# A change to a kernel

A Trainium2 kernel in raw Bass. Each change is traced through the code before it is run; then its result is given, and at the end why.

## The inputs

From the reference program:

~~~python
D_MODEL = 1024
BATCH = 1
SEQ = 1024
DEPTH = 1
DEC_BATCH = 1
DEC_SEQ = 512
PAST_LEN = 128
MIX_WIDTH = D_MODEL
POOL_WIDTH = MIX_WIDTH // 2
HG_WIDTH = MIX_WIDTH - POOL_WIDTH
POOL_WINDOWS = (2, 4, 8, 16)
POOL_GROUPS = len(POOL_WINDOWS)
POOL_GROUP_DIM = POOL_WIDTH // POOL_GROUPS
HG_EXPAND = 128
HG_HEADS = HG_WIDTH // HG_EXPAND
HG_DK = HG_EXPAND
HG_DV = HG_WIDTH // HG_HEADS
CHUNK = 16
IN_COLS = POOL_WIDTH + 5 * HG_WIDTH
N_GROUPS = 4
EXPERTS_PER_GROUP = 8
N_EXPERTS = N_GROUPS * EXPERTS_PER_GROUP
TOP_K = 2
D_EXPERT = D_MODEL // 2
EXPERT_BLOCK = 128
EPS = 1e-6
kernel_name = 'hybrid_pool_hgrn2_hiermoe_encoder'
_drawn_inputs = setup_inputs
def setup_inputs(seed: int = 0) -> dict:
    key = jax.random.key(seed)
    ks = jax.random.split(key, 20)
    def nrm(k, shape, scale):
        return jax.random.normal(k, shape, jnp.float32) * scale
    return {
        'x_prompt': nrm(ks[0], (BATCH, SEQ, D_MODEL), 1.0),
        'x_sample': nrm(ks[1], (DEC_BATCH, DEC_SEQ, D_MODEL), 1.0),
        'w_in': nrm(ks[2], (DEPTH, D_MODEL, IN_COLS), D_MODEL ** -0.5),
        'w_out': nrm(ks[3], (DEPTH, MIX_WIDTH, D_MODEL), MIX_WIDTH ** -0.5),
        'pool_w': nrm(ks[4], (DEPTH, POOL_GROUPS, POOL_GROUP_DIM, POOL_GROUP_DIM), POOL_GROUP_DIM ** -0.5),
        'pool_scale': 1.0 + nrm(ks[5], (DEPTH, POOL_WIDTH), 0.02),
        'hg_lb_fwd': nrm(ks[6], (DEPTH + 1, HG_WIDTH), 0.5),
        'hg_lb_bwd': nrm(ks[7], (DEPTH + 1, HG_WIDTH), 0.5),
        'hg_norm_gain': 1.0 + nrm(ks[8], (DEPTH, HG_DV), 0.02),
        'norm_mix': 1.0 + nrm(ks[9], (DEPTH, D_MODEL), 0.02),
        'norm_ffn': 1.0 + nrm(ks[10], (DEPTH, D_MODEL), 0.02),
        'router_group_w': nrm(ks[11], (DEPTH, D_MODEL, N_GROUPS), D_MODEL ** -0.5),
        'router_group_b': nrm(ks[12], (DEPTH, N_GROUPS), 0.01),
        'router_expert_w': nrm(ks[13], (DEPTH, D_MODEL, N_EXPERTS), D_MODEL ** -0.5),
        'router_expert_b': nrm(ks[14], (DEPTH, N_EXPERTS), 0.01),
        'expert_w1': nrm(ks[15], (DEPTH, N_EXPERTS, D_MODEL, D_EXPERT), D_MODEL ** -0.5),
        'expert_w3': nrm(ks[16], (DEPTH, N_EXPERTS, D_MODEL, D_EXPERT), D_MODEL ** -0.5),
        'expert_w2': nrm(ks[17], (DEPTH, N_EXPERTS, D_EXPERT, D_MODEL), D_EXPERT ** -0.5),
        'norm_final': 1.0 + nrm(ks[18], (D_MODEL,), 0.02),
    }
def setup_inputs(seed=0):
    import zlib
    import numpy as np
    out = dict(_drawn_inputs(seed))
    spreads = {}
    factors = {'pool_scale': 8.324,
     'hg_norm_gain': 11.744,
     'router_group_b': 15.991,
     'router_expert_b': 16.537,
     'norm_final': 8.404,
     'norm_ffn': 3.816}
    for name, (base, spread) in spreads.items():
        noise = np.random.default_rng([zlib.crc32(name.encode()), seed]).standard_normal(out[name].shape)
        drawn = base * np.exp(spread * noise) if base else spread * noise
        out[name] = jnp.asarray(drawn.astype(out[name].dtype))
    for name, factor in factors.items():
        out[name] = (out[name] * factor).astype(out[name].dtype)
    return out
~~~

## The kernel

This version passes the check below. Parts that the changes do not touch are left out, as marked.

~~~python
import concourse.bass as bass
from concourse import mybir
from contextlib import ExitStack
P = 128
D = 1024
KT = D // P
T_PROMPT, T_SAMPLE = 1024, 512
T = T_PROMPT + T_SAMPLE
NT = T // P
GT = 512
NG = T // GT
BG = GT // P
HEADS = 4
SUB = 32
NSUB = P // SUB
# ... lines 16 to 24 left out
POOL_W = T + 4 * PAD
EPS = 1e-6
FWD, BWD = 0, 1
# ... lines 28 to 33 left out
PK = POOLS + HEADS - 2
# ... lines 35 to 37 left out
N_GROUPS, PER_GROUP = 4, 8
NE = N_GROUPS * PER_GROUP
NLOG = N_GROUPS + NE
FE = 512
FT = FE // P
MAX_BLOCKS = (2 * T + NE * (P - 1)) // P
MIN_BLOCKS = 2 * T // P
BLOCK_COLUMNS = MAX_BLOCKS + 2
# ... lines 46 to 53 left out
def trunk_program(nc, x_all, w_in, w_out, pool_w, cols, rows, inv_count, router_w,
                  w1, w3, w2, out):
    f32, i32, u32 = mybir.dt.float32, mybir.dt.int32, mybir.dt.uint32
# ... lines 57 to 66 left out
    def sb(stack, name, shape, dt=f32):
        return stack.enter_context(nc.sbuf_tensor(name, shape, dt))
    with always:
        def sem(name):
            return always.enter_context(nc.semaphore(name))
        bank = [always.enter_context(nc.psum_tensor(f"bank{i}", [P, 512], f32)) for i in range(8)]
# ... lines 73 to 80 left out
        early = sb(always, "early", [P, 4 * POOL_W])
        class Region:
            def __init__(self, tensor):
                self.tensor, self.at = tensor, 0
            def take(self, *dims):
                n = 1
                for d in dims:
                    n *= d
                names = "abcd"[:len(dims)]
                flat = self.tensor[:, self.at:self.at + n]
                self.at += n
                if len(dims) == 1:
                    return flat
                return flat.rearrange(f"p ({' '.join(names)}) -> p {' '.join(names)}",
                                      **{c: d for c, d in zip(names[1:], dims[1:])})
        nT = Region(wide).take(KT, T)
        wsec = Region(mid).take(SECTIONS, KT, P)
        in_early = Region(early).take(4, POOL_W)
        xin = in_early[:, 0:2, 0:D]
        xs = in_early[:, 2:4, 0:D]
        ptok, pwin, pinv = in_early[:, 0, :], [in_early[:, 1, :], in_early[:, 2, :]], in_early[:, 3, :]
        wfirst = Region(early).take(PK, D)
        region = Region(mid)
        mixp = region.take(2, PK, P)
        xp = region.take(2, D)
        mixt = region.take(2, KT - PK, P)
        region = Region(wide)
        wrest = region.take(KT - PK, D)
        x1t = region.take(2, D)
        xnt = region.take(2, D)
        xres = region.take(2, D)
        assert region.at >= 2 * FT * D
        rowc = region.take(R_N)
        rw = region.take(KT, NLOG)
        xnT = region.take(KT, P)
        logits = region.take(NT, NLOG)
        w2t = Region(wide).take(2, FT, D)
# ... lines 118 to 123 stand in the diff
        ogate = sb(mixing, "ogate", [P, NG, GT])
        keep = sb(mixing, "keep", [P, GT])
        logf = sb(mixing, "logf", [P, GT])
        cum = sb(mixing, "cum", [P, GT])
        dist = sb(mixing, "dist", [P, GT])
        exq = sb(mixing, "exq", [P, GT])
        exk = sb(mixing, "exk", [P, GT])
        LW = NSUB * (P + SUB)
        lev = [sb(mixing, f"lev{d}", [P, BG, LW]) for d in (FWD, BWD)]
        small = sb(mixing, "small", [P, BG, 9])
        smalle = sb(mixing, "smalle", [P, 2, BG, 9])
        qs = sb(mixing, "qs", [P, GT])
        qint = sb(mixing, "qint", [P, GT])
        kst = sb(mixing, "kst", [P, GT])
        ktok = sb(mixing, "ktok", [P, BG, P])
        vtok = sb(mixing, "vtok", [P, NT, P])
        scT = [sb(mixing, f"scT{d}", [P, BG, P]) for d in (FWD, BWD)]
        state = sb(mixing, "state", [P, BG + 1, P])
        obwd = sb(mixing, "obwd", [P, T])
        osum = sb(mixing, "osum", [P, GT])
        osq = sb(mixing, "osq", [P, GT])
        rms = sb(mixing, "rms", [P, GT])
        mixst = sb(mixing, "mixst", [P, NG, GT])
        scan_mask = sb(mixing, "scan_mask", [P, GT])
# ... lines 148 to 152 left out
        wpool = sb(mixing, "wpool", [P, POOLS, P])
        zeros = sb(mixing, "zeros", [P, D])
        pooled = rin[:, :, :, :].rearrange("p a b c -> p (a b c)")[:, 0:POOL_W]
        mixing.pop_all().close()
        experts, blockwise = ExitStack(), ExitStack()
        wup = sb(experts, "wup", [P, 2, 2, KT, FE])
        w1t, w3t = wup[:, :, 0, :, :], wup[:, :, 1, :, :]
        final = wup[:, :, :, :, :].rearrange("p s w k n -> p (s w k n)")[:, 0:NT * D].rearrange(
            "p (t d) -> p t d", d=D)
        gate = sb(experts, "gate", [P, NT, 2])
        token_of = sb(experts, "token_of", [P, BLOCK_COLUMNS], i32)
        gate_of = sb(experts, "gate_of", [P, BLOCK_COLUMNS])
        expert_of = sb(experts, "expert_of", [P, BLOCK_COLUMNS], i32)
        blocks_over = sb(experts, "blocks_over", [P, 1], i32)
        group_rank = sb(blockwise, "group_rank", [P, N_GROUPS])
        expert_rank = sb(blockwise, "expert_rank", [P, NE])
        token_id = sb(blockwise, "token_id", [P, NT])
        row_id = sb(blockwise, "row_id", [P, 1])
        lane = sb(blockwise, "lane", [P, P])
        before = sb(blockwise, "before", [P, P])
        masked = sb(blockwise, "masked", [P, NT, NE])
        pick = [sb(blockwise, f"pick{j}", [P, NT, NE]) for j in range(2)]
        work = sb(blockwise, "work", [P, NT, NE])
        slots = sb(blockwise, "slots", [P, NT, NE])
# ... lines 177 to 182 stand in the diff
        bsum = sb(blockwise, "bsum", [P, BLOCK_COLUMNS])
# ... lines 184 to 192 stand in the diff
        xgT = sb(blockwise, "xgT", [P, KT, P])
        sil = sb(blockwise, "sil", [P, FE])
        hid = sb(blockwise, "hid", [P, FE])
        hidT = sb(blockwise, "hidT", [P, FT, P])
        junk = sb(blockwise, "junk", [P, D])
        fss = sb(blockwise, "fss", [P, 3, NT])
        blockwise.pop_all().close()
        experts.pop_all().close()
        consts_ready = sem("consts_ready")
        cols_loaded = sem("cols_loaded")
        x_loaded = [sem(f"x_loaded{s}") for s in range(2)]
        tails_zeroed = sem("tails_zeroed")
        rms_ready = sem("rms_ready")
        rstd_ready = sem("rstd_ready")
        xs_ready = sem("xs_ready")
        xs2_ready = sem("xs2_ready")
        xT_ready = sem("xT_ready")
        nT_ready = sem("nT_ready")
        w_loaded = [sem(f"w_loaded{s}") for s in range(SECTIONS)]
        gemm_done = sem("gemm_done")
        usig_ready = sem("usig_ready")
        act_units = sem("act_units")
        dve_units = sem("dve_units")
        u_stored = [sem(f"u_stored{s}") for s in range(3)]
# ... lines 217 to 243 left out
        mix_stored = [sem(f"mix_stored{s}") for s in range(NG)]
        wout_loaded = sem("wout_loaded")
        wrest_loaded = sem("wrest_loaded")
        mixp_loaded = [sem(f"mixp_loaded{s}") for s in range(2)]
        xp_loaded = [sem(f"xp_loaded{s}") for s in range(2)]
        part_done = sem("part_done")
        part_ready = sem("part_ready")
        part_stored = [sem(f"part_stored{s}") for s in range(3)]
        mixt_loaded = [sem(f"mixt_loaded{s}") for s in range(2)]
        xres_loaded = [sem(f"xres_loaded{s}") for s in range(2)]
        wo_ready = sem("wo_ready")
        x1_ready = sem("x1_ready")
        rms2_ready = sem("rms2_ready")
        xn_ready = sem("xn_ready")
        x1_stored = [sem(f"x1_stored{s}") for s in range(2)]
        xn_stored = [sem(f"xn_stored{s}") for s in range(2)]
        xnT_ready = sem("xnT_ready")
        xnT_copied = sem("xnT_copied")
        router_ready = sem("router_ready")
        logits_ready = sem("logits_ready")
        ranks_ready = sem("ranks_ready")
        gexp_ready = sem("gexp_ready")
        gexp_done = sem("gexp_done")
        picks_ready = sem("picks_ready")
        count_ready = sem("count_ready")
# ... lines 269 to 275 stand in the diff
        pool_turn = sem("pool_turn")
        xg_loaded = [sem(f"xg_loaded{s}") for s in range(2)]
        w1_loaded = [sem(f"w1_loaded{s}") for s in range(2)]
        w3_loaded = [sem(f"w3_loaded{s}") for s in range(2)]
        w2_loaded = [sem(f"w2_loaded{s}") for s in range(2)]
        xgT_ready = sem("xgT_ready")
        xgT_copied = sem("xgT_copied")
        h1_ready = sem("h1_ready")
        h3_ready = sem("h3_ready")
        sil_ready = sem("sil_ready")
        hid_ready = sem("hid_ready")
        hidT_ready = sem("hidT_ready")
        hidT_copied = sem("hidT_copied")
        y_ready = sem("y_ready")
        y_copied = sem("y_copied")
        y_added = [sem(f"y_added{s}") for s in range(2)]
        final_loaded = [sem(f"final_loaded{i}") for i in range(NT // 2)]
        rms3_ready = sem("rms3_ready")
        gain_ready = sem("gain_ready")
        out_ready = sem("out_ready")
        out_stored = sem("out_stored")
        dve_step = sem("dve_step")
        act_step = sem("act_step")
        pool_step = sem("pool_step")
        PROJ = bank[0:3]
        TK, TV, KV, SC, OUT = bank[3:8]
        XT = bank[3:5]
        MS = TV
        CONSTS = 10
        def ge(eng, s, value):
            if not isinstance(value, int) or value > 0:
                eng.wait_ge(s, value)
# ... lines 308 to 312 left out
            def link(self, ins):
                ins.then_inc(self.sem, 1)
                self.n += 1
                self.eng.wait_ge(self.sem, self.value())
# ... lines 317 to 346 left out
        def _(sp):
# ... lines 348 to 365 left out
            for c in range(POOLS):
                ge(sp, pooled_ready, c)
# ... lines 368 to 373 left out
            def load_part(t):
                ge(sp, part_ready, 2 * t - 2)
# ... lines 376 to 382 left out
            def recurrence_loads(h):
# ... lines 384 to 391 left out
                for n, (d, g) in enumerate(STEPS):
# ... lines 393 to 395 left out
                    ge(sp, kT_ready, h * NS + (n - 1))
# ... lines 397 to 400 left out
                    if d == BWD:
                        gg = NG - 1 - g
                        ge(sp, mix_ready, h * NG + (gg + 1 - NG))
# ... lines 404 to 454 left out
            def load_expert(b, s):
                e = sp.value_load(expert_of[0:1, ds(b, 1)], min_val=0, max_val=NE - 1)
# ... lines 457 to 486 left out
        def _(pool):
# ... lines 488 to 508 left out
            def store_unit(h, u):
                s, (sec, g) = u % 3, divmod(u, NG)
# ... lines 511 to 525 left out
            def store_part(v):
                t, half = divmod(v, 2)
# ... lines 528 to 547 left out
                    if more:
                        store_unit(h + 1, BEFORE + PER_STEP * n + 1)
                    elif n + 1 < NS:
                        store_part(PARTS_PER_STEP * n + 4)
                        store_part(PARTS_PER_STEP * n + 5)
                pool.wait_ge(mix_ready, h * NG + NG)
                store_mix(h * P + POOLS * P, NG - 1)
            recurrence_stores(0)
            with pool.Fori(1, HEADS - 1) as h:
                recurrence_stores(h)
            recurrence_stores(HEADS - 1)
            for g in range(NG):
                pool.wait_ge(mix_stored[g], 16 * (POOLS + HEADS))
            pool.wait_ge(tails_zeroed, 32)
            pool.iota(group_rank[:, :], pattern=[[-1, N_GROUPS]], base=N_GROUPS, channel_multiplier=0,
                      allow_small_or_imprecise_dtypes=True)
            pool.iota(expert_rank[:, :], pattern=[[-1, NE]], base=NE, channel_multiplier=0,
                      allow_small_or_imprecise_dtypes=True)
            pool.iota(token_id[:, :], pattern=[[P, NT]], base=-T, channel_multiplier=1,
                      allow_small_or_imprecise_dtypes=True)
            pool.iota(lane[:, :], pattern=[[1, P]], base=0, channel_multiplier=0,
                      allow_small_or_imprecise_dtypes=True)
            pool.iota(row_id[:, :], pattern=[[0, 1]], base=0, channel_multiplier=1,
                      allow_small_or_imprecise_dtypes=True)
            pool.affine_select(out=before[:, :], in_=ones[:, :], compare_op=ALU.is_gt, fill=0.0,
# ... lines 573 to 580 stand in the diff
                pool.wait_ge(xn_stored[s], 8 * NT)
                pool.wait_ge(x1_stored[s], 8 * NT)
            used = pool.value_load(blocks_over[0:1, 0:1], min_val=0, max_val=MAX_BLOCKS - MIN_BLOCKS) + MIN_BLOCKS
            def gather_rows(b, s):
                pool.wait_ge(gidx_ready, b + 1)
                pool.sem_inc(pool_turn, 1)
                pool.indirect_dma_start(out=xg[:, s, :], out_offset=None, in_=xn_dram[:, :],
                                        in_offset=bass.IndirectOffsetOnAxis(ap=gidx[:, s:s + 1], axis=0)
                                        ).then_inc(xg_loaded[s], 16)
            def add_outputs(b, s):
                pool.wait_ge(y_copied, 2 * b + 2)
                if not static(b, 0):
                    pool.wait_ge(y_added[1 - s], 8 * b + (8 * s))
                pool.sem_inc(pool_turn, 1)
                pool.indirect_dma_start(out=x1_dram[:, :],
                                        out_offset=bass.IndirectOffsetOnAxis(ap=sidx[:, s:s + 1], axis=0),
                                        in_=yst[:, s, :], in_offset=None, compute_op=ALU.add
                                        ).then_inc(y_added[s], 16)
            for b in range(3):
                gather_rows(b, b % 2)
            gather_rows(3, 1)
            add_outputs(0, 0)
            gather_rows(4, 0)
            add_outputs(1, 1)
            with pool.Fori(1, (MAX_BLOCKS - 1) // 2) as i:
# ... lines 606 to 616 left out
        def _(act):
# ... lines 618 to 620 left out
            def normalise(t, s, i):
                act.wait_ge(x_loaded[s], i * 16 + 16)
                ge(act, xT_ready, 2 * t - 2)
# ... lines 624 to 641 left out
            def pool_outputs(c):
                for g in range(NG):
                    act.wait_ge(py_ready, c * NG + g + 1)
                    ge(act, mix_stored[g], 16 * c)
                    act.activation(mixst[:, g, :], bank[3 + g][:, :], ACT.Copy,
                                   scale=colc[:, C_SCALE + c:C_SCALE + c + 1]).then_inc(pmix_ready, 1)
            def gate_unit(h, u):
                act.wait_ge(gemm_done, unit_number(h, u + 1))
                if by_dve(u):
                    ge(act, dve_units, h * (2 * NG) + (sum(by_dve(v) for v in range(u)) + POOL_UNITS))
                    act.activation(usig[:, :], PROJ[u % 3][:, :], ACT.Sigmoid).then_inc(usig_ready, 1)
                else:
                    ge(act, u_stored[u % 3], h * (16 * SECTIONS) + 16 * (u // 3))
                    act.activation(ustage[:, u % 3, :], PROJ[u % 3][:, :],
                                   ACT.Copy if u // NG == VAL else ACT.Sigmoid).then_inc(act_units, 1)
            def log_forget(h, n):
# ... lines 658 to 661 left out
                ge(act, dist_ready, h * NS + n)
# ... lines 663 to 679 left out
            def inverse_rms(h, k):
                act.wait_ge(ms_ready, h * NG + (k + 1))
                ge(act, mix_ready, h * NG + k)
# ... lines 683 to 731 left out
            def copy_xnT(t):
                for half in range(2):
                    act.wait_ge(xnT_ready, 2 * t + (half + 1))
                    act.activation(xnT[:, half * KT // 2:(half + 1) * KT // 2, :],
                                   bank[4 + half][:, :].rearrange("p (k c) -> p k c", c=P),
# ... lines 737 to 759 left out
            def copy_xgT(b):
                for half in range(2):
                    act.wait_ge(xgT_ready, 2 * b + (half + 1))
                    act.activation(xgT[:, half * KT // 2:(half + 1) * KT // 2, :],
                                   bank[half][:, :].rearrange("p (k c) -> p k c", c=P),
                                   ACT.Copy).then_inc(xgT_copied, 1)
            def expert_block(b, s):
                act.wait_ge(h1_ready, b + 1)
                ge(act, hid_ready, b)
                act.activation(sil[:, :], bank[2][:, :], ACT.Silu).then_inc(sil_ready, 1)
# ... lines 770 to 786 left out
        def _(dve):
# ... lines 788 to 791 left out
            def scale_tile(t, s):
# ... lines 793 to 795 left out
                dve.tensor_scalar(xs[:, s, D // 2:D], xin[:, s, D // 2:D], rstd[:, s:s + 1], None,
                                  ALU.mult).then_inc(xs2_ready, 1)
            def into_nT(t):
                for half in range(2):
                    k0 = half * KT // 2
                    dve.wait_ge(xT_ready, 2 * t + half + 1)
                    dve.tensor_tensor(nT[:, k0:k0 + KT // 2, ds(t * P, P)],
                                      XT[half][:, :].rearrange("p (k c) -> p k c", c=P),
                                      colc[:, C_MIX + k0:C_MIX + k0 + KT // 2].unsqueeze(2)
                                      .to_broadcast([P, KT // 2, P]), ALU.mult).then_inc(nT_ready, 1)
# ... lines 806 to 818 left out
            link(dve.tensor_tensor(lbx[:, :, :], lbw[:, :, 0, :], lbw[:, :, 1, :], ALU.add))
            link(dve.reciprocal(lbx[:, :, :], lbx[:, :, :]))
            for d in (FWD, BWD):
                link(dve.tensor_tensor(lbs[:, :, 3 * d], lbw[:, d, 0, :], lbx[:, d, :], ALU.mult))
                link(dve.tensor_scalar(lbs[:, :, 3 * d + 1], lbs[:, :, 3 * d], -1.0, 1.0, ALU.mult, ALU.add))
                link(dve.tensor_scalar(lbs[:, :, 3 * d + 2], lbs[:, :, 3 * d], -1.0, None, ALU.add))
# ... lines 825 to 827 left out
            def pool_group(c):
# ... lines 829 to 834 left out
                ge(dve, py_ready, c * NG)
                a, b, lo, hi = ptok, pwin[0], 0, POOL_W
                for i in range(c + 1):
                    back, ahead = (1, 0) if i == 0 else (1 << (i - 1), 1 << (i - 1))
                    lo, hi = lo + back, hi - ahead
                    link(dve.tensor_tensor(b[:, lo:hi], a[:, lo - back:hi - back], a[:, lo + ahead:hi + ahead],
                                           ALU.add))
# ... lines 842 to 844 left out
                link(dve.tensor_tensor(a[:, span], a[:, span], pinv[:, span], ALU.mult))
                dve.tensor_tensor(pooled[:, span], a[:, span], ptok[:, span], ALU.subtract).then_inc(pooled_ready, 1)
                dve.wait_ge(pooled_ready, c + 1)
            def silu_unit(h, u):
                if not by_dve(u):
                    return
                ge(dve, u_stored[u % 3], h * (16 * SECTIONS) + 16 * (u // 3))
                dve.wait_ge(usig_ready, h * (2 * NG) + sum(by_dve(v) for v in range(u + 1)))
                dve.tensor_tensor(ustage[:, u % 3, :], usig[:, :], PROJ[u % 3][:, :],
                                  ALU.mult).then_inc(dve_units, 1)
# ... lines 855 to 858 left out
            def exponents(h, n):
# ... lines 860 to 864 left out
                dve.tensor_scalar(keep[:, :], rin[:, n % 2, 1, :], lbcur[:, 3 * d + 2:3 * d + 3],
                                  lbcur[:, 3 * d + 1:3 * d + 2], ALU.mult, ALU.add)
                dve.wait_ge(logf_ready, h * NS + (n + 1))
                link(dve.tensor_tensor_scan(cum[:, :], scan_mask[:, :], logf[:, :], 0.0, ALU.mult, ALU.add))
                c4 = blocks(cum)
                last = c4[:, :, NSUB - 1, SUB - 1:SUB]
                link(dve.tensor_copy(small[:, :, 8:9], last))
# ... lines 872 to 887 left out
            def queries_and_keys(h, n):
# ... lines 889 to 891 left out
                ge(dve, sc_ready, h * NS + n)
                link(dve.tensor_tensor(qs[:, :], rin[:, n % 2, 0, :], exq[:, :], ALU.mult))
                diagonal = lv[:, :, :].rearrange("p b (s c) -> p b s c", c=P + SUB)[:, :, :, 0:SUB]
                link(dve.tensor_tensor(diagonal, blocks(keep), blocks(exk), ALU.mult))
                order = range(1, NSUB) if d == FWD else range(NSUB - 2, -1, -1)
                for j in order:
# ... lines 898 to 900 left out
                    link(dve.tensor_tensor(lv[:, :, j * P + lo:j * P + hi], lv[:, :, src * P + lo:src * P + hi],
                                           smalle[:, n % 2, :, f:f + 1].to_broadcast([P, BG, hi - lo]), ALU.mult))
                full = (NSUB - 1) * P if d == FWD else 0
                ge(dve, kT_ready, h * NS + n)
                dve.tensor_tensor(kst[:, :].rearrange("p (b c) -> p b c", c=P), lv[:, :, full:full + P],
                                  smalle[:, n % 2, :, 7:8].to_broadcast([P, BG, P]), ALU.mult).then_inc(keys_ready, 1)
            def state_queries(h, n):
                ge(dve, o_ready, h * NS + n)
                dve.tensor_tensor(blocks(qint), blocks(qs),
                                  smalle[:, n % 2, :, 3:7].unsqueeze(3).to_broadcast([P, BG, NSUB, SUB]),
                                  ALU.mult).then_inc(qint_ready, 1)
            def states_and_scores(h, n):
                d, g = STEPS[n]
                first, rest = (0, range(BG)) if d == FWD else (BG, range(BG - 1, -1, -1))
                ge(dve, o_ready, h * NS + n)
# ... lines 916 to 920 left out
                for b in rest:
# ... lines 922 to 924 left out
                    ins = dve.scalar_tensor_tensor(out=state[:, dst, :], in0=state[:, src, :],
                                                   scalar=smalle[:, n % 2, b, 8:9], in1=KV[:, b * P:(b + 1) * P],
                                                   op0=ALU.mult, op1=ALU.add)
# ... lines 928 to 934 left out
            def sum_outputs(h, n):
# ... lines 936 to 938 left out
                dve.tensor_tensor(osum[:, :], OUT[:, :], obwd[:, g * GT:(g + 1) * GT], ALU.add).then_inc(osum_ready, 1)
            def mixer_output(h, g):
                dve.wait_ge(rr_ready, h * NG + (g + 1))
                dve.wait_ge(mix_stored[g], h * 16 + 16 * POOLS)
                link(dve.scalar_tensor_tensor(out=mixst[:, g, :], in0=osum[:, :], scalar=colc[:, C_GAIN:C_GAIN + 1],
                                              in1=rms[:, :], op0=ALU.mult, op1=ALU.mult))
                dve.wait_ge(ogate_loaded[g], h * 16 + 16)
                dve.tensor_tensor(mixst[:, g, :], mixst[:, g, :], ogate[:, g, :], ALU.mult).then_inc(mix_ready, 1)
            def add_part(v):
                t, half = divmod(v, 2)
# ... lines 949 to 955 left out
                dve.tensor_tensor(ustage[:, v % 3, :], PROJ[v % 3][:, :],
                                  xp[:, t % 2, half * HALF:(half + 1) * HALF], ALU.add).then_inc(part_ready, 1)
# ... lines 958 to 1001 left out
            def residual(t, s):
# ... lines 1003 to 1005 left out
                for half in range(2):
                    cs = slice(half * 512, (half + 1) * 512)
                    dve.wait_ge(wo_ready, 2 * t + (half + 1))
                    dve.tensor_tensor(x1t[:, s, cs], bank[2 * s + half][:, :], xres[:, s, cs],
                                      ALU.add).then_inc(x1_ready, 1)
                dve.wait_ge(rms2_ready, t + 1)
                link(dve.reciprocal(rstd[:, 0:1], ss[:, 1:2]))
                dve.scalar_tensor_tensor(out=xnt[:, s, :], in0=x1t[:, s, :], scalar=rstd[:, 0:1],
                                         in1=rowc[:, R_FFN:R_FFN + D], op0=ALU.mult,
                                         op1=ALU.mult).then_inc(xn_ready, 1)
            def add_bias(t):
                dve.wait_ge(router_ready, t + 1)
                dve.tensor_tensor(logits[:, ds(t, 1), :].rearrange("p o c -> p (o c)"), bank[6][:, 0:NLOG],
                                  rowc[:, R_BIAS:R_BIAS + NLOG], ALU.add).then_inc(logits_ready, 1)
# ... lines 1020 to 1035 left out
            over_tiles = [P, NT, NE]
            def spread(x, n):
                return x.unsqueeze(2).to_broadcast([P, NT, n])
            def first_max(values, rank, n, best, scratch_, chosen):
                ranks = rank.unsqueeze(1).to_broadcast([P, NT, n])
                link(dve.tensor_reduce(best, values, axis=AX.X, op=ALU.max))
                link(dve.tensor_tensor(scratch_, values, spread(best, n), ALU.is_equal))
                link(dve.tensor_tensor(scratch_, scratch_, ranks, ALU.mult))
                link(dve.tensor_reduce(top[:, 3, :], scratch_, axis=AX.X, op=ALU.max))
                link(dve.tensor_tensor(chosen, ranks, spread(top[:, 3, :], n), ALU.is_equal))
            g_logits, e_logits = logits[:, :, 0:N_GROUPS], logits[:, :, N_GROUPS:NLOG]
            group_hot = slots[:, :, 0:N_GROUPS]
            first_max(g_logits, group_rank[:, :], N_GROUPS, top[:, 0, :], grp[:, :, :], group_hot)
            dve.tensor_tensor(grp[:, :, :], g_logits, spread(top[:, 0, :], N_GROUPS),
                              ALU.subtract).then_inc(gexp_ready, 1)
            link(dve.tensor_scalar(masked[:, :, 0:N_GROUPS], group_hot, BIG, -BIG, ALU.mult, ALU.add))
            link(dve.tensor_copy(work[:, :, :].rearrange("p t (g e) -> p t g e", g=N_GROUPS),
                                 masked[:, :, 0:N_GROUPS].unsqueeze(3)
                                 .to_broadcast([P, NT, N_GROUPS, PER_GROUP])))
            link(dve.tensor_tensor(masked[:, :, :], work[:, :, :], e_logits, ALU.add))
            first_max(masked[:, :, :], expert_rank[:, :], NE, top[:, 0, :], work[:, :, :], pick[0][:, :, :])
            link(dve.scalar_tensor_tensor(out=masked[:, :, :], in0=pick[0][:, :, :], scalar=-BIG,
                                          in1=masked[:, :, :], op0=ALU.mult, op1=ALU.add))
            first_max(masked[:, :, :], expert_rank[:, :], NE, top[:, 1, :], work[:, :, :], pick[1][:, :, :])
            dve.tensor_tensor(top[:, 1, :], top[:, 1, :], top[:, 0, :], ALU.subtract).then_inc(gexp_ready, 1)
            dve.tensor_tensor(work[:, :, :], pick[0][:, :, :], pick[1][:, :, :], ALU.add).then_inc(picks_ready, 1)
            dve.wait_ge(gexp_done, 2)
            link(dve.tensor_reduce(top[:, 2, :], grp[:, :, :], axis=AX.X, op=ALU.add))
            link(dve.tensor_scalar(top[:, 3, :], top[:, 1, :], 1.0, None, ALU.add))
            link(dve.tensor_tensor(top[:, 2, :], top[:, 2, :], top[:, 3, :], ALU.mult))
            link(dve.reciprocal(top[:, 2, :], top[:, 2, :]))
            link(dve.tensor_copy(gate[:, :, 0], top[:, 2, :]))
            link(dve.tensor_tensor(gate[:, :, 1], top[:, 2, :], top[:, 1, :], ALU.mult))
            dve.wait_ge(count_ready, 1)
            totals = bank[1][:, 0:NT * NE].rearrange("p (t e) -> p t e", e=NE)
# ... lines 1071 to 1080 stand in the diff
            nb = BLOCK_COLUMNS
            bc3 = bcmp[:, :].rearrange("p (b e) -> p b e", e=NE)
            link(dve.tensor_tensor(bc3[:, :, :], bend[:, :].unsqueeze(1).to_broadcast([P, nb, NE]),
                                   lane[:, 0:nb].unsqueeze(2).to_broadcast([P, nb, NE]), ALU.is_le))
            link(dve.tensor_reduce(bsum[:, :], bc3[:, :, :], axis=AX.X, op=ALU.add))
            link(dve.tensor_scalar(bsum[:, :], bsum[:, :], float(NE - 1), None, ALU.min))
            dve.tensor_copy(expert_of[:, :], bsum[:, :]).then_inc(blocks_known, 1)
            link(dve.tensor_tensor(bend[:, :], bend[:, :], bcount[:, :], ALU.subtract))
            link(dve.tensor_scalar(bend[:, :], bend[:, :], float(P), None, ALU.mult))
            link(dve.tensor_tensor(slots[:, :, :], bank[0][:, 0:NT * NE].rearrange("p (t e) -> p t e", e=NE),
                                   offset[:, 0:NT, :], ALU.add))
            link(dve.tensor_tensor(slots[:, :, :], slots[:, :, :],
                                   bend[:, :].unsqueeze(1).to_broadcast(over_tiles), ALU.add))
            for j in range(2):
                link(dve.tensor_tensor(masked[:, :, :], pick[j][:, :, :], slots[:, :, :], ALU.mult))
                link(dve.tensor_reduce(where[:, j, :], masked[:, :, :], axis=AX.X, op=ALU.add))
            flat = where[:, :, :].rearrange("p j t -> p (j t)")
            link(dve.tensor_copy(whole[:, 0, :], flat))
            link(dve.tensor_single_scalar(whole[:, 1, :], whole[:, 0, :], 7, ALU.logical_shift_right))
            link(dve.tensor_single_scalar(whole[:, 2, :], whole[:, 0, :], P - 1, ALU.bitwise_and))
# ... lines 1101 to 1117 stand in the diff
            def next_rows(b, s):
                if not (isinstance(b, int) and b < 2):
                    dve.wait_ge(xg_loaded[s], b * 8 - 8 * s)
                    dve.wait_ge(xgT_ready, 2 * b - 2)
                dve.tensor_copy(gidx[:, s:s + 1], token_of[:, ds(b, 1)]).then_inc(gidx_ready, 1)
            def hidden(b):
                dve.wait_ge(sil_ready, b + 1)
                dve.wait_ge(h3_ready, b + 1)
                ge(dve, hidT_ready, b)
                dve.tensor_tensor(hid[:, :], sil[:, :], bank[3][:, :], ALU.mult).then_inc(hid_ready, 1)
            def copy_hidT(b):
                dve.wait_ge(hidT_ready, b + 1)
                dve.tensor_copy(hidT[:, :, :], bank[4][:, :].rearrange("p (k c) -> p k c", c=P)
                                ).then_inc(hidT_copied, 1)
            def copy_y(b, s):
                if not (isinstance(b, int) and b < 2):
                    dve.wait_ge(y_added[s], b * 8 - 8 * s)
                dve.tensor_copy(sidx[:, s:s + 1], token_of[:, ds(b, 1)])
                for half in range(2):
                    dve.wait_ge(y_ready, 2 * b + (half + 1))
                    dve.tensor_scalar(yst[:, s, half * 512:(half + 1) * 512], bank[5 + half][:, :],
                                      gate_of[:, ds(b, 1)], None, ALU.mult).then_inc(y_copied, 1)
# ... lines 1140 to 1145 stand in the diff
                copy_hidT(b - 1)
                hidden(b)
                copy_y(b - 1, 1 - s)
            expert_step(1, 1)
            expert_step(2, 0)
            with dve.Fori(1, (MAX_BLOCKS - 1) // 2) as i:
                for s in (1, 0):
                    b = 2 * i + (2 - s)
                    with dve.If(b < used):
                        expert_step(b, s)
            dve.wait_ge(hidT_ready, used)
            dve.tensor_copy(hidT[:, :, :], bank[4][:, :].rearrange("p (k c) -> p k c", c=P)).then_inc(hidT_copied, 1)
            for s in range(2):
                with dve.If(((used + (1 - s)) & 1) < 1):
                    copy_y(used - 1, s)
            dve.wait_ge(xgT_copied, 2 * used + 2)
            for half in range(2):
                dve.tensor_copy(bank[half][:, :], rowc[:, R_FINAL + half * 512:R_FINAL + (half + 1) * 512]
                                ).then_inc(gain_ready, 1)
            dve.wait_ge(gain_ready, 2)
            chain.start()
            with dve.Fori(0, NT) as t:
                chain.enter(t, 1)
                dve.wait_ge(rms3_ready, t + 1)
                link(dve.reciprocal(fss[:, 2, ds(t, 1)], fss[:, 1, ds(t, 1)]))
                for half in range(2):
                    x = final[:, ds(t, 1), half * 512:(half + 1) * 512].rearrange("p o d -> p (o d)")
                    dve.scalar_tensor_tensor(out=x, in0=x, scalar=fss[:, 2, ds(t, 1)], in1=bank[half][:, :],
                                             op0=ALU.mult, op1=ALU.mult).then_inc(out_ready, 1)
            chain.leave(NT)
        @block.tensor
        def _(pe):
            pe.wait_ge(consts_ready, CONSTS)
            def transpose_x(t, s):
                for half in range(2):
                    pe.wait_ge(xs2_ready if half else xs_ready, t + 1)
                    ge(pe, nT_ready, 2 * t + (half - 1))
                    for k in range(KT // 2):
                        c0 = (half * KT // 2 + k) * P
                        last = pe.transpose(XT[half][:, k * P:(k + 1) * P], xs[:, s, c0:c0 + P], ident[:, :])
                    last.then_inc(xT_ready, 1)
            def product(u, slot, g):
                for k in range(KT):
                    last = pe.matmul(PROJ[u % 3][:, :], wsec[:, slot, k, :], nT[:, k, g * GT:(g + 1) * GT],
                                     start=(k == 0), stop=(k == KT - 1))
                last.then_inc(gemm_done, 1)
            def pool_unit(j):
                c, g = divmod(j, NG)
                if g == 0:
                    pe.wait_ge(w_loaded[c], 16)
                ge(pe, dve_units, j - 2)
                product(j, c, g)
            def unit(h, u):
                sec, g = divmod(u, NG)
# ... lines 1200 to 1208 left out
            def pool_map(c):
# ... lines 1210 to 1212 left out
                for g in range(NG):
                    ge(pe, pmix_ready, (c - 1) * NG + g + 1)
                    c0 = pool_column(g * GT)
                    pe.matmul(bank[3 + g][:, :], wpool[:, c, :], pooled[:, c0:c0 + GT],
# ... lines 1217 to 1234 left out
            def to_tokens(h, n):
# ... lines 1236 to 1238 left out
                ge(pe, ktok_ready, r)
                if d == BWD:
                    ge(pe, rr_ready, h * NG)
# ... lines 1242 to 1244 left out
                for b in range(BG):
                    last = pe.transpose(TK[:, b * P:(b + 1) * P], kst[:, b * P:(b + 1) * P], ident[:, :])
                last.then_inc(kT_ready, 1)
            def scores_and_updates(h, n):
                d, g = STEPS[n]
                r = h * NS + n
                ge(pe, st_ready, r)
                for b in range(BG):
                    for j in range(NSUB):
                        c0 = b * P + j * SUB
                        last = pe.matmul(SC[:, c0:c0 + SUB], lev[d][:, b, j * P:(j + 1) * P], qs[:, c0:c0 + SUB],
                                         start=True, stop=True)
                last.then_inc(sc_ready, 1)
                pe.wait_ge(ktok_ready, r + 1)
                for b in range(BG):
                    last = pe.matmul(KV[:, b * P:(b + 1) * P], ktok[:, b, :], vtok[:, g * BG + b, :],
                                     start=True, stop=True)
                last.then_inc(kv_ready, 1)
            def block_outputs(h, n):
# ... lines 1264 to 1269 left out
                else:
                    ge(pe, osum_ready, h * NG + (n - NG if n else 0))
                for b in range(BG):
                    cs = slice(b * P, (b + 1) * P)
                    pe.matmul(OUT[:, cs], vtok[:, g * BG + b, :], scT[d][:, b, :], start=True, stop=False)
                    last = pe.matmul(OUT[:, cs], state[:, b if d == FWD else b + 1, :], qint[:, cs],
                                     start=False, stop=True)
                last.then_inc(o_ready, 1)
            def mean_square(h, g):
# ... lines 1279 to 1281 left out
                ge(pe, rr_ready, h * NG + g)
                pe.matmul(MS[:, :], ones[:, :], osq[:, :], start=True, stop=True).then_inc(ms_ready, 1)
            def first_part(t):
# ... lines 1285 to 1287 left out
                for half in range(2):
# ... lines 1289 to 1293 left out
                    for k in range(PK):
                        last = pe.matmul(PROJ[v % 3][:, :], mixp[:, t % 2, k, :],
                                         wfirst[:, k, half * HALF:(half + 1) * HALF],
                                         start=(k == 0), stop=(k == PK - 1))
                    last.then_inc(part_done, 1)
# ... lines 1299 to 1325 left out
            def project_half(t, s, half):
# ... lines 1327 to 1330 left out
                for k in range(PK, KT):
                    last = pe.matmul(bank[2 * s + half][:, :], mixt[:, s, k - PK, :],
                                     wrest[:, k - PK, half * HALF:(half + 1) * HALF], start=(k == PK), stop=(k == KT - 1))
                last.then_inc(wo_ready, 1)
            def transpose_tile(t, s):
# ... lines 1336 to 1338 left out
                for half in range(2):
                    ge(pe, xnT_copied, 2 * t + (half - 1))
                    for k in range(KT // 2):
                        c0 = (half * KT // 2 + k) * P
                        last = pe.transpose(bank[4 + half][:, k * P:(k + 1) * P], xnt[:, s, c0:c0 + P], ident[:, :])
                    last.then_inc(xnT_ready, 1)
            def route_tile(t):
                pe.wait_ge(xnT_copied, 2 * t + 2)
                ge(pe, logits_ready, t)
                for k in range(KT):
                    last = pe.matmul(bank[6][:, 0:NLOG], xnT[:, k, :], rw[:, k, :],
                                     start=(k == 0), stop=(k == KT - 1))
                last.then_inc(router_ready, 1)
            for t in range(2):
                project_half(t, t, 0)
                project_half(t, t, 1)
            for t in range(2, 4):
                project_half(t, t % 2, 0)
                transpose_tile(t - 2, t % 2)
                project_half(t, t % 2, 1)
                route_tile(t - 2)
            with pe.Fori(2, NT // 2) as i:
                for s in range(2):
                    project_half(2 * i + s, s, 0)
                    transpose_tile(2 * i + (s - 2), s)
                    project_half(2 * i + s, s, 1)
                    route_tile(2 * i + (s - 2))
            for s in range(2):
                transpose_tile(NT - 2 + s, s)
                route_tile(NT - 2 + s)
            pe.wait_ge(picks_ready, 1)
            chosen = work[:, :, :].rearrange("p t e -> p (t e)")
            pe.matmul(bank[0][:, 0:NT * NE], before[:, :], chosen, start=True, stop=True)
            pe.matmul(bank[1][:, 0:NT * NE], ones[:, :], chosen, start=True, stop=True).then_inc(count_ready, 1)
            nb = BLOCK_COLUMNS
# ... lines 1374 to 1381 stand in the diff
                pe.wait_ge(xg_loaded[s], b * 8 + (16 - 8 * s))
                for half in range(2):
                    ge(pe, xgT_copied, 2 * b + (half - 1))
                    for k in range(KT // 2):
                        c0 = (half * KT // 2 + k) * P
                        last = pe.transpose(bank[half][:, k * P:(k + 1) * P], xg[:, s, c0:c0 + P], ident[:, :])
                    last.then_inc(xgT_ready, 1)
            def up(b, s, weights, loaded, out_bank, free, done):
                pe.wait_ge(loaded[s], b * 8 + (16 - 8 * s))
                ge(pe, free, b)
                for k in range(KT):
                    last = pe.matmul(bank[out_bank][:, :], xgT[:, k, :], weights[:, s, k, :],
                                     start=(k == 0), stop=(k == KT - 1))
                last.then_inc(done, 1)
            def first_up(b, s):
                pe.wait_ge(xgT_copied, 2 * b + 2)
                up(b, s, w1t, w1_loaded, 2, sil_ready, h1_ready)
            def second_up(b, s):
                up(b, s, w3t, w3_loaded, 3, hid_ready, h3_ready)
            def transpose_hidden(b):
                pe.wait_ge(hid_ready, b + 1)
                ge(pe, hidT_copied, b)
                for k in range(FT):
                    last = pe.transpose(bank[4][:, k * P:(k + 1) * P], hid[:, k * P:(k + 1) * P], ident[:, :])
                last.then_inc(hidT_ready, 1)
            def down(b, s):
                pe.wait_ge(w2_loaded[s], b * 8 + (16 - 8 * s))
                pe.wait_ge(hidT_copied, b + 1)
                for half in range(2):
                    ge(pe, y_copied, 2 * b + (half - 1))
                    for k in range(FT):
                        last = pe.matmul(bank[5 + half][:, :], hidT[:, k, :], w2t[:, s, k, half * 512:(half + 1) * 512],
                                         start=(k == 0), stop=(k == FT - 1))
                    last.then_inc(y_ready, 1)
# ... lines 1416 to 1436 left out
def kernel(**inputs):
# ... lines 1438 to 1454 left out
    arrays = {
# ... lines 1456 to 1459 left out
        "w1": a["expert_w1"].reshape(NE * D, FE), "w3": a["expert_w3"].reshape(NE * D, FE),
        "w2": a["expert_w2"].reshape(NE * FE, D),
# ... lines 1462 to 1467 left out
~~~

## The check

Each version is built for the chip and then run in the instruction-level simulator with its race detector on. The run must end, and the outputs must be finite and agree with the reference within bounds. A version can fail by a data race, a semaphore race, a deadlock, NaN or inf, wrong values, a read of memory that it has not written, or a refusal by the build. The simulator fills memory that was never written with NaN and refuses most reads of bytes that still belong to an earlier tile.

## Change 1, to the kernel above

~~~diff
--- before.py
+++ after.py
@@ -118,6 +118,10 @@
         region = Region(mid)
         xg = region.take(2, D)
         yst = region.take(2, D)
+        region = Region(early)
+        hot = region.take(2 * NT, P)
+        hotb = region.take(2 * NT, BLOCK_COLUMNS)
+        hotg = region.take(2 * NT, BLOCK_COLUMNS)
         ustage = sb(mixing, "ustage", [P, 3, GT])
         usig = sb(mixing, "usig", [P, GT])
         rin = sb(mixing, "rin", [P, 2, 3, GT])
@@ -177,6 +181,7 @@
         grp = sb(blockwise, "grp", [P, NT, N_GROUPS])
         top = sb(blockwise, "top", [P, 4, NT])
         offset = sb(blockwise, "offset", [P, NT + 1, NE])
+        tokens_up = sb(blockwise, "tokens_up", [P, NE], i32)
         bcount = sb(blockwise, "bcount", [P, NE])
         bend = sb(blockwise, "bend", [P, NE])
         bcmp = sb(blockwise, "bcmp", [P, BLOCK_COLUMNS * NE])
@@ -184,9 +189,6 @@
         where = sb(blockwise, "where", [P, 2, NT])
         whole = sb(blockwise, "whole", [P, 3, 2 * NT], i32)
         parts = sb(blockwise, "parts", [P, 2, 2 * NT])
-        HOT = 4
-        hot = sb(blockwise, "hot", [P, HOT, P])
-        hotb = sb(blockwise, "hotb", [P, HOT, 2, BLOCK_COLUMNS])
         slot_free = sb(blockwise, "slot_free", [P, BLOCK_COLUMNS])
         gidx = sb(blockwise, "gidx", [P, 2], i32)
         sidx = sb(blockwise, "sidx", [P, 2], i32)
@@ -269,7 +271,10 @@
         parts_ready = sem("parts_ready")
         hot_ready = sem("hot_ready")
         hotrow_ready = sem("hotrow_ready")
-        hot_used = sem("hot_used")
+        tokens_summed = sem("tokens_summed")
+        hotg_ready = sem("hotg_ready")
+        gates_summed = sem("gates_summed")
+        gates_known = sem("gates_known")
         blocks_known = sem("blocks_known")
         routed = sem("routed")
         gidx_ready = sem("gidx_ready")
@@ -573,8 +578,7 @@
                                base=0, pattern=[[1, P]], channel_multiplier=-1).then_inc(ranks_ready, 1)
             pool.wait_ge(parts_ready, 1)
             for c in range(2 * NT):
-                ge(pool, hot_used, c + 1 - HOT)
-                pool.tensor_scalar(hot[:, c % HOT, :], lane[:, :], parts[:, 1, c:c + 1], None,
+                pool.tensor_scalar(hot[:, c, :], lane[:, :], parts[:, 1, c:c + 1], None,
                                    ALU.is_equal).then_inc(hotrow_ready, 1)
             pool.wait_ge(routed, 1)
             for s in range(2):
@@ -1071,10 +1075,9 @@
             link(dve.memset(offset[:, 0, :], 0.0))
             for t in range(NT):
                 link(dve.tensor_tensor(offset[:, t + 1, :], totals[:, t, :], offset[:, t, :], ALU.add))
-            link(dve.memset(bcount[:, :], 0.0))
-            for j in range(NT):
-                link(dve.scalar_tensor_tensor(out=bcount[:, :], in0=offset[:, NT, :], scalar=float(j * P),
-                                              in1=bcount[:, :], op0=ALU.is_gt, op1=ALU.add))
+            link(dve.tensor_scalar(tokens_up[:, :], offset[:, NT, :], float(P - 1), None, ALU.add))
+            link(dve.tensor_single_scalar(tokens_up[:, :], tokens_up[:, :], 7, ALU.logical_shift_right))
+            link(dve.tensor_copy(bcount[:, :], tokens_up[:, :]))
             link(dve.memset(bcmp[:, 0:NE], 1.0))
             link(dve.tensor_tensor_scan(bend[:, :], bcmp[:, 0:NE], bcount[:, :], 0.0, ALU.mult, ALU.add))
             link(dve.tensor_scalar(blocks_over[:, :], bend[:, NE - 1:NE], -float(MIN_BLOCKS), None, ALU.add))
@@ -1101,17 +1104,13 @@
             dve.tensor_copy(parts[:, :, :], whole[:, 1:3, :]).then_inc(parts_ready, 1)
             dve.wait_ge(parts_ready, 1)
             for c in range(2 * NT):
-                ge(dve, hot_used, c + 1 - HOT)
-                j, t = divmod(c, NT)
-                dve.tensor_scalar(hotb[:, c % HOT, 0, :], lane[:, 0:nb], parts[:, 0, c:c + 1],
-                                  token_id[:, t:t + 1], ALU.is_equal, ALU.mult)
-                dve.tensor_scalar(hotb[:, c % HOT, 1, :], lane[:, 0:nb], parts[:, 0, c:c + 1],
-                                  gate[:, t, j:j + 1], ALU.is_equal, ALU.mult).then_inc(hot_ready, 1)
-            dve.wait_ge(hot_used, 2 * NT)
+                t = c % NT
+                dve.tensor_scalar(hotb[:, c, :], lane[:, 0:nb], parts[:, 0, c:c + 1],
+                                  token_id[:, t:t + 1], ALU.is_equal, ALU.mult).then_inc(hot_ready, 1)
+            dve.wait_ge(tokens_summed, 1)
             link(dve.tensor_scalar(slot_free[:, :], bank[2][:, 0:nb], 0.0, row_id[:, 0:1], ALU.is_equal, ALU.mult))
             link(dve.scalar_tensor_tensor(out=slot_free[:, :], in0=bank[2][:, 0:nb], scalar=float(T),
                                           in1=slot_free[:, :], op0=ALU.add, op1=ALU.add))
-            dve.tensor_copy(gate_of[:, :], bank[2][:, nb:2 * nb])
             dve.tensor_copy(token_of[:, :], slot_free[:, :]).then_inc(routed, 1)
             dve.wait_ge(routed, 1)
             used = dve.value_load(blocks_over[0:1, 0:1], min_val=0, max_val=MAX_BLOCKS - MIN_BLOCKS) + MIN_BLOCKS
@@ -1140,6 +1139,13 @@
             next_rows(0, 0)
             next_rows(1, 1)
             next_rows(2, 0)
+            for c in range(2 * NT):
+                j, t = divmod(c, NT)
+                dve.tensor_scalar(hotg[:, c, :], lane[:, 0:nb], parts[:, 0, c:c + 1],
+                                  gate[:, t, j:j + 1], ALU.is_equal, ALU.mult).then_inc(hotg_ready, 1)
+            dve.wait_ge(gates_summed, 1)
+            dve.tensor_copy(gate_of[:, :], bank[7][:, 0:nb]).then_inc(gates_known, 1)
+            dve.wait_ge(gates_known, 1)
             hidden(0)
             def expert_step(b, s):
                 next_rows(b + 2, s)
@@ -1374,8 +1380,14 @@
             for c in range(2 * NT):
                 pe.wait_ge(hot_ready, c + 1)
                 pe.wait_ge(hotrow_ready, c + 1)
-                pe.matmul(bank[2][:, 0:2 * nb], hot[:, c % HOT, :], hotb[:, c % HOT, :, :].rearrange("p j b -> p (j b)"),
-                          start=(c == 0), stop=(c == 2 * NT - 1)).then_inc(hot_used, 1)
+                last = pe.matmul(bank[2][:, 0:nb], hot[:, c, :], hotb[:, c, :],
+                                 start=(c == 0), stop=(c == 2 * NT - 1))
+            last.then_inc(tokens_summed, 1)
+            for c in range(2 * NT):
+                pe.wait_ge(hotg_ready, c + 1)
+                last = pe.matmul(bank[7][:, 0:nb], hot[:, c, :], hotg[:, c, :],
+                                 start=(c == 0), stop=(c == 2 * NT - 1))
+            last.then_inc(gates_summed, 1)
             pe.wait_ge(routed, 1)
             used = pe.value_load(blocks_over[0:1, 0:1], min_val=0, max_val=MAX_BLOCKS - MIN_BLOCKS) + MIN_BLOCKS
             def transpose_rows(b, s):
~~~

### Trace

1. The diff, hunk by hunk.
 - Line 118: `hot`, `hotb` and `hotg` become views of `early`, taken as `(2 * NT, P)` and twice `(2 * NT, BLOCK_COLUMNS)`.
 - Line 177: new `tokens_up`, [P, NE], i32. Line 184: the old rotating `hot` and `hotb` tensors and `HOT` go.
 - Line 269: `hot_used` goes; `tokens_summed`, `hotg_ready`, `gates_summed` and `gates_known` come.
 - Pool line 573: `hot[:, c, :]`, with no `hot_used` wait.
 - DVE line 1071: block counts by add, shift and copy in place of the comparison loop.
 - DVE line 1101: the loop writes only `hotb`; the wait becomes `tokens_summed`; the `gate_of` copy leaves.
 - DVE line 1140: after three `next_rows` calls, a loop writes `hotg`, then `gates_summed`, `gate_of` from `bank[7]`, and `gates_known`.
 - PE line 1374: token matmuls into `bank[2]`, gate matmuls into `bank[7]`, then the old `pe.wait_ge(routed, 1)`.

2. Space in `early`. NT = 1536 / 128 = 12, so 2 * NT = 24. MAX_BLOCKS = (3072 + 32 * 127) // 128 = 7136 // 128 = 55, so BLOCK_COLUMNS = 57. The takes are 24 * 128 = 3072, then 24 * 57 = 1368 twice, in all 5808 elements. `early` has 4 * POOL_W with POOL_W = 1536 + 4 * PAD, so at least 6144. The views fit, and they do not overlap each other.

3. Do earlier users of `early` still hold it? `wfirst` is its last named view, read by the first-part matmuls. `part_done` leads to `add_part`, whose `part_ready` comes from the DVE. Routing follows on the DVE, and Pool writes `hot` only after `pool.wait_ge(parts_ready, 1)`, an increment by the DVE far beyond the last part. The loads into `wfirst` come before the matmuls that consumed them. So the new writes are ordered behind the old reads.

4. Does the new `bcount` agree with the old? The old loop counted the j in 0..11 with total > 128 * j, which is the ceiling of total / 128 for totals up to 1536. The new one adds 127 and shifts right by 7: total 0 gives 127 >> 7 = 0, total 1 gives 128 >> 7 = 1, total 128 gives 255 >> 7 = 1, total 1536 gives 1663 >> 7 = 12. One expert cannot get a token twice, because the first pick is pushed down by `-BIG`, so 1536 is the ceiling. The values are small integers, exact in fp32, and the Trainium skill states that logical shifts act on raw bits, which an i32 tile serves. Each step is linked. Equal results.

5. Removal of the `hot_used` waits. They protected four rotating slots. Now c runs 0..23 and each trip has its own slot: c = 0, 12 and 23 write `hot[:, 0]`, `hot[:, 12]` and `hot[:, 23]` once each. PE waits `hot_ready >= c + 1` and `hotrow_ready >= c + 1` before the matmul of c. No reuse remains, so nothing is lost there.

6. `bank[2]` and the token sum. The matmuls start at c = 0 and stop at c = 23, and the last one increments `tokens_summed`. As the Trainium skill has it, MATMULs complete in program order, so one increment on the last covers all 24. The DVE then reads `bank[2]` in two linked instructions, copies to `token_of` and raises `routed`. PE does not write `bank[2]` again before `first_up`, which lies behind `pe.wait_ge(routed, 1)`. Closed.

7. `bank[7]`. It was `OUT` during mixing. Expert code uses banks 0 and 1 for transposes, 2 and 3 for the up products, 4 for `hidT`, 5 and 6 for y. Nothing printed writes bank 7 in the expert phase, and `start=(c == 0)` opens its group afresh. No conflict is seen.

8. Does the wait graph around the moved gate sum close? PE program order is: 24 token matmuls; then for each c `pe.wait_ge(hotg_ready, c + 1)` and a gate matmul; then `pe.wait_ge(routed, 1)`; then the expert work, whose `transpose_rows` raises `xgT_ready` once per half.
 DVE program order is: `routed`; `next_rows(0, 0)`; `next_rows(1, 1)`; `next_rows(2, 0)`; then the `hotg` loop with `.then_inc(hotg_ready, 1)`.
 Run `next_rows` by hand. For b = 0 and b = 1, `isinstance(b, int) and b < 2` holds, so both waits are skipped and `gidx_ready` goes to 1, then 2. For b = 2, s = 0, the guard fails to skip: `dve.wait_ge(xg_loaded[s], b * 8 - 8 * s)` asks for 16, and `dve.wait_ge(xgT_ready, 2 * b - 2)` asks for 2.

9. Can those two be met? `xg_loaded[0]` reaches 16 through Pool's gather of block 0, which needs `gidx_ready >= 1` and, before that, `routed` and `xn_stored`. That can be met. `xgT_ready >= 2` needs both halves of `transpose_rows` for block 0 on PE. The printed increment is `last.then_inc(xgT_ready, 1)` in that function, defined and called after the gate loop. PE stands at c = 0 of the gate loop, on `pe.wait_ge(hotg_ready, 1)`. `hotg_ready` is raised only by the DVE loop, which follows `next_rows(2, 0)` on the same queue.
 So DVE waits for `xgT_ready` = 2 while it is 0, and PE waits for `hotg_ready` = 1 while it is 0.

10. Could a left-out line or reordering break the ring? The DVE is a strict FIFO per the Trainium skill, and the semaphore waits are in its stream, so `hotg` cannot pass the wait. TensorE's reordering only pulls weight loads ahead; its MATMULs and transposes stay in order. The diff context shows `next_rows(2, 0)` directly followed by the new loop, and the gate loop directly followed by `routed` and the `transpose_rows` definition. No printed increment elsewhere feeds either semaphore. In the old code PE had no `hotg` wait, so transposes of block 0 freed `next_rows(2, 0)`; the new gate loop placed ahead of them closes the circle.

11. Remaining places. `gate_of` is first read in `copy_y`, called from `expert_step(1, 1)`, after `gates_known`; that order is right on paper but unreached. `hotg` has 24 separate slots and each operand is in SBUF.

12. Weighing. Space, block counts, slot reuse and banks all close. The cycle between `next_rows(2, 0)` and the gate matmuls does not depend on timing and is met on every schedule, before the first expert block. Forecast: DVE and PE stop waiting on each other, and the run hangs.

Verdict before the run: it deadlocks (chance of passing: 3 in 100).

### Result

The version deadlocked.

~~~text
DeadlockException: Deadlock detected!
simulate(): machine quiescent with 58 timeline(s) still parked — deadlock:
  core 0 I-1015: parked on SemWait { wait: SyncWait { sync_type: semaphore, id: 197, ant_name: Some("gidx_ready"), wait_mode: sem_ge_imm, wait_value: Some(3), wait_reg: None }, receive_overhead_ns: 8 }
  core 0 I-1866: parked on SemWait { wait: SyncWait { sync_type: semaphore, id: 207, ant_name: Some("xgT_ready"), wait_mode: sem_ge_imm, wait_value: Some(1), wait_reg: None }, receive_overhead_ns: 8 }
  core 0 I-3620: parked on SemWait { wait: SyncWait { sync_type: semaphore, id: 207, ant_name: Some("xgT_ready"), wait_mode: sem_ge_imm, wait_value: Some(2), wait_reg: None }, receive_overhead_ns: 7 }
[cut]
~~~

## Trying a fix

Step 9 found it. `xgT_ready` at 2 is the wait of `next_rows(2, 0)`; `gidx_ready` at 3 is Pool's `gather_rows(2, 0)` behind it; `xgT_ready` at 1 is likely `copy_xgT(0)`. The other parked waits are cut. Writing `hotg` before `next_rows(2, 0)` breaks the ring.

~~~diff
--- before.py
+++ after.py
@@ -1139,5 +1139,4 @@
             next_rows(0, 0)
             next_rows(1, 1)
-            next_rows(2, 0)
             for c in range(2 * NT):
                 j, t = divmod(c, NT)
@@ -1147,4 +1146,5 @@
             dve.tensor_copy(gate_of[:, :], bank[7][:, 0:nb]).then_inc(gates_known, 1)
             dve.wait_ge(gates_known, 1)
+            next_rows(2, 0)
             hidden(0)
             def expert_step(b, s):
~~~

After `next_rows(1, 1)` the DVE raises `hotg_ready` to 24 with no wait on the expert phase. PE then finishes the gate sum, raises `gates_summed` and reaches the transposes that `next_rows(2, 0)` needs. Blocks 0 and 1 are still gathered beside the gate sum. No count or space changes. The remaining risk is a race over `early` or `bank[7]` with left-out lines, which the deadlock could have hidden; the printed order makes that unlikely. Chance of passing: 88 in 100.

The patched version passed the check.

The run confirms that the reordered DVE queue ends the deadlock and that the `early` views and `bank[7]` raise no fault in the simulator; the patched version was not run on a chip. The patch cures the fault and keeps the change. It gives up issuing block 2's row index before the gate sum. Moving PE's gate loop behind block 0's transposes would also break the ring, but was not tried.

## Why change 1 failed

The deciding rule follows from the code's waits and queue order: an in-order queue must not stand on a wait whose increment another queue issues only after work that this queue has yet to feed. Before change 1, PE went from the combined sum and `routed` straight to the transposes, so the early call was safe.

A chip would hang as well, since the waits are in the code's own streams. Not run there.

The trace in hindsight. The forecast was right. Steps 8 and 9 decided it, and their two wait values recount. Step 3 rested partly on left-out lines, the waits in `add_part` and the loads into `early`; step 2 could only bound `POOL_W`, since PAD is not printed.

To carry over. When work is split off and placed between existing calls on two in-order engines, check every wait that precedes it on one queue against increments the other queue issues only after it.
